# A change to a kernel

A Trainium2 kernel in raw Bass for eight cores. Each change is traced through the code before it is run; then its result is given, and at the end why.

## The inputs

From the reference program:

~~~python
D_MODEL = 1024
BATCH = 8
SEQ = 2048
DEPTH = 1
N_MEM = 256
CONV_DIM = 512
CONV_WIDTH = 31
N_HEADS = 8
N_KV_HEADS = 2
HEAD_DIM = 64
WINDOW = 128
BLOCK = 128
N_MEM_HEADS = 4
MEM_HEAD_DIM = 128
N_BUCKETS = 32
MAX_DISTANCE = 128
N_BRANCHES = 3
D_FF = int(math.ceil(8 * D_MODEL / 3 / 256)) * 256
DEEPNORM_ALPHA = (2 * DEPTH) ** 0.25
DEEPNORM_BETA = (8 * DEPTH) ** -0.25
LN_EPS = 1e-5
NEG_INF = -1e30
ATTN_Q_DIM = N_HEADS * HEAD_DIM
KV_DIM = N_KV_HEADS * HEAD_DIM
MEM_DIM = N_MEM_HEADS * MEM_HEAD_DIM
IN_WIDTHS = (2 * CONV_DIM, ATTN_Q_DIM, KV_DIM, KV_DIM, MEM_DIM, N_BRANCHES * D_MODEL)
IN_DIM = sum(IN_WIDTHS)
kernel_name = "hybrid_conv_window_gqa_memory_encoder"
def setup_inputs(seed: int = 0) -> dict:
    key = jax.random.key(seed)
    ks = jax.random.split(key, 24)
    f32 = jnp.float32
    L = DEPTH
    def nrm(k, shape, scale):
        return jax.random.normal(k, shape, f32) * scale
    beta = DEEPNORM_BETA
    return {
        "x": nrm(ks[0], (BATCH, SEQ, D_MODEL), 1.0),
        "mem": nrm(ks[1], (BATCH, N_MEM, D_MODEL), 1.0),
        "rel_bias": nrm(ks[2], (N_BUCKETS, N_HEADS), 0.5),
        "w_in": nrm(ks[3], (L, D_MODEL, IN_DIM), D_MODEL ** -0.5),
        "b_gate": nrm(ks[4], (L, N_BRANCHES * D_MODEL), 0.1),
        "conv_dw_w": nrm(ks[5], (L, CONV_WIDTH, CONV_DIM), CONV_WIDTH ** -0.5),
        "conv_dw_b": nrm(ks[6], (L, CONV_DIM), 0.02),
        "conv_ln_g": 1.0 + nrm(ks[7], (L, CONV_DIM), 0.02),
        "conv_ln_b": nrm(ks[8], (L, CONV_DIM), 0.02),
        "w_conv_out": nrm(ks[9], (L, CONV_DIM, D_MODEL), beta * CONV_DIM ** -0.5),
        "attn_sink": nrm(ks[10], (L, N_HEADS), 0.5),
        "w_attn_out": nrm(ks[11], (L, ATTN_Q_DIM, D_MODEL), beta * ATTN_Q_DIM ** -0.5),
        "w_mem_kv": nrm(ks[12], (L, D_MODEL, 2 * MEM_DIM), D_MODEL ** -0.5),
        "w_mem_out": nrm(ks[13], (L, MEM_DIM, D_MODEL), beta * MEM_DIM ** -0.5),
        "w_o": nrm(ks[14], (L, D_MODEL, D_MODEL), beta * D_MODEL ** -0.5),
        "ln1_g": 1.0 + nrm(ks[15], (L, D_MODEL), 0.02),
        "ln1_b": nrm(ks[16], (L, D_MODEL), 0.02),
        "w_ffn_in": nrm(ks[17], (L, D_MODEL, 2 * D_FF), D_MODEL ** -0.5),
        "w_ffn_out": nrm(ks[18], (L, D_FF, D_MODEL), beta * D_FF ** -0.5),
        "ln2_g": 1.0 + nrm(ks[19], (L, D_MODEL), 0.02),
        "ln2_b": nrm(ks[20], (L, D_MODEL), 0.02),
    }
~~~

## The kernel

This version passes the check below. Parts that the changes do not touch are left out, as marked.

~~~python
import math
import numpy as np
import concourse.bass as bass
import concourse.mybir as mybir
from concourse.bass_utils import run_bass_kernel_spmd
F32 = mybir.dt.float32
BF16 = mybir.dt.bfloat16
I32 = mybir.dt.int32
ALU = mybir.AluOpType
AF = mybir.ActivationFunctionType
D = 1024
T = 2048
NMEM = 256
IN_DIM = 5376
DFF = 2816
ALPHA = 2.0 ** 0.25
LN_EPS = 1e-5
KB = 1024
UW = T + 48
ORDER = (
    "wawawaawwawaaaawaawawwtamwawamtwwcmwaawuamcwtwcwawcmawcmmamcwawawcautwccamcuaacutwtwawmacmamwuwac"
    "cwcacwamccawwatwctwwacaagwaucwwacccaogmaggggcmoagacawgmccamtamgagcwoumcucwwcatwumcgacaawgcwmcaucc"
# ... lines 23 to 28 stand in the diff
        self.sem, self.n, self.by = nc.alloc_semaphore(name), 0, by
    def count(self, step):
        self.n += self.by
        self[step] = (self.sem, self.n)
        return self[step]
class Queue:
    def __init__(self, eng):
        self.eng, self.reached = eng, {}
    def wait_ge(self, sem, value):
        if self.reached.get(id(sem), 0) < value:
            self.reached[id(sem)] = value
            self.eng.wait_ge(sem, value)
class Plan:
# ... lines 42 to 46 left out
        self.bank, self.room, self.full, self.drained, self.behind = {}, {}, {}, {}, {}
# ... lines 48 to 51 left out
    def add(self, *step):
        self.steps.append(step)
        self.behind[step] = self.tail
        return step
# ... lines 56 to 76 left out
        self.drained[step] = (self.drained_sem[b], self.drained_n[b])
# ... lines 78 to 84 left out
def make_plan(nc):
    p = Plan(nc)
    sig = {}
    def signal(name, by=1):
        sig[name] = Signal(nc, name, by)
# ... lines 90 to 100 left out
    xsum = signal("token_sums")
# ... lines 102 to 113 left out
    have_u, taps_due = set(), []
# ... lines 115 to 126 left out
        at, cached[0] = cached[0], min(22, cached[0] + n)
# ... lines 128 to 168 left out
    def scores(n, kb):
# ... lines 170 to 175 left out
        freed[s] = prob_end.get(r)
# ... lines 177 to 203 left out
    def straight(items):
        for f in items:
# ... lines 206 to 234 left out
    for at, g in ((-12, lambda: xsum_step(0, 0)), (-9, lambda: xsum_step(0, 1)), (-6, lambda: wsum_step(1, 0)),
                  (-3, lambda: xsum_step(0, 2))):
# ... lines 237 to 272 left out
    tiles = [("V", i, "wide") for i in range(5)] + [("gb", i, gb_end[i]) for i in (3, 2, 1, 4)]
# ... lines 274 to 367 left out
        at = p.tail
        unit(3, 0, b, [lambda: wsum_step(3, b + 1, at)] if b < 2 else [])
    p.add("LOADWO")
    for tb in range(2):
        p.add("X", tb)
    w1sum = signal("ffn_weight_sums")
    st = signal("row_squares")
    mean = signal("row_means")
    var = signal("row_variance_terms")
    rs = signal("row_rstd")
    ln1 = signal("ln1_rows")
    x1b = signal("ln1_rows_bf16")
# ... lines 380 to 395 stand in the diff
        unit(3, 1, b, [lambda: fold_w1(b)] if b < 2 else [])
    tail = held.pop()
    uth.count(p.add("TH12", tail))
    gated(("GT12", tail), tail, 0, 1, ("O12", tail), place["P6", tail])
    ends = {"wide": wide_end, "dp2": dp2_end, "gates": p.tail, "merged": gsum["GT12", tail]}
    w1_end[2] = w1_end[3] = ends["gates"]
    p.add("X", 2)
    p.add("LN1T", 1)
    for tb in range(3, 16):
        p.add("X", tb)
        if tb == 5:
            load_w1(2)
    load_w1(3)
# ... lines 409 to 423 left out
    def lines(t, lo, hi):
        if lo <= t - 3 < hi:
            x1b.count(p.add("LNB", t - 3))
        if lo <= t - 4 < hi:
            p.fill(p.add("XT", t - 4))
        if lo <= t < hi:
            st.count(p.add("LNQ", t))
            rows_small(t)
        if lo <= t - 4 < hi:
            s = p.add("XTE", t - 4)
            p.drain(s, p.bank["XT", t - 4])
    def rows(t, lo, hi):
        if lo <= t - 2 < hi:
            scale(t - 2)
        if lo <= t - 1 < hi:
            center(t - 1)
    def chain(t, lo, hi):
        store_rows()
        lines(t, lo, hi)
        rows(t, lo, hi)
    def token_sums(P):
        for i in range(4):
            fsum.count(p.add("FSUM", P, i))
    T_end = {}
    begun = set()
    silu12 = []
    def f1(u, prev, fill=lambda: None, part=None, extra=lambda: None):
        new = u is not None and ("A1", u) not in begun
        if u is not None:
            load_w1(u + 2)
            up, n = u % 2, u % 22 // 2 % 2
            key = ("u",) if up else ("g", n)
        if new:
# ... lines 457 to 459 left out
            freed[s] = T_end.get((key, 0))
        if prev is not None:
# ... lines 462 to 465 left out
            freed[s] = T_end.get("22")
# ... lines 467 to 474 left out
        if prev is not None:
# ... lines 476 to 478 left out
            extra()
            fill()
        if part == "head":
            return
        if u is not None and ("A6", u) not in begun:
# ... lines 484 to 488 left out
            freed[s] = T_end.get((key, 1))
            if not up:
                silu.count(s)
        if prev is not None:
            s = p.add("A4", prev)
# ... lines 494 to 497 left out
            else:
                silu.count(s)
                freed[s] = T_end.get("21")
            fill()
            s = p.add("A3", prev)
            p.fill(s, onto=z)
            w1_end[prev % 4] = p.full[s]
# ... lines 505 to 512 left out
        if u is not None and part is None:
            fold_w1(u + 2)
    for tb in range(16):
        if tb == 15:
            ends["ffn"] = p.tail
            f1(0, None, part="head")
        p.fill(p.add("WO", tb), 2)
        if tb == 15:
            f1(0, None, part="second")
        s = p.add("WOH", tb)
        p.bank[s] = p.bank["WO", tb]
        p.full[s] = p.full["WO", tb]
        p.tail = p.full[s]
        if tb == 13:
            token_sums(0)
        s = p.add("LNH", tb)
        p.drain(s, p.bank["WO", tb], 2)
        if tb == 7:
            fold_w1(2)
# ... lines 532 to 535 left out
    for u in range(22):
        t = 10 + u // 2
        load_w1(u + 2)
        store_rows()
        f1(u, u - 1 if u else None, extra=(lambda: rows(t, 8, 16)) if u % 2 else lambda: None)
# ... lines 541 to 544 left out
    def f2_part(tb, n):
        i = got.get(tb, 0)
# ... lines 547 to 554 left out
    def drain_f1(u, tb):
        f1(None, u, lambda: f2_part(tb, 5))
    ln2r = signal("ln2_rows")
    form = signal("w2_sums")
    asum = signal("ffn_activation_sums")
    vr2 = signal("ln2_variance")
    part2 = signal("ln2_scaled")
    cent = signal("ln2_centered")
    def load_hb(tb):
        p.add("HB", tb)
    def small(tb):
        vr2.count(p.add("L2S", tb))
        rs.count(("L2S", tb))
    def center2(tb):
        cent.count(p.add("L2C", tb))
# ... lines 570 to 577 stand in the diff
            f2_part(tb, at - got.get(tb, 0))
            f()
        f2_part(tb, 44)
# ... lines 581 to 632 stand in the diff
    def square(tb, h):
        st.count(p.add("PQ", tb, h))
    def pair_row(tb, i, parts):
        ln2r.count(p.add("PR", tb, i, parts))
        p.add("OSTP", tb, i, parts)
    def pair_rows(tb, parts=1):
        return ([lambda i=i: cent.count(p.add("PC", tb, i, parts)) for i in range(parts)] +
                [lambda i=i: pair_row(tb, i, parts) for i in range(parts)])
    def f2_pair(tb, todo, counts):
        last = tb == 14
        a, b = tb, tb + 1
        def filler(i):
            for _ in range(counts[i]):
                if todo:
                    todo.pop(0)()
# ... lines 648 to 671 left out
        product("B6", x, keep=True)
# ... lines 673 to 676 left out
        if not last:
# ... lines 678 to 682 left out
            product("B4", x)
        else:
            p3()
            filler(4)
            stats2(a)
            cent.count(p.add("PC", a, 0, 1))
            p7()
            s = p.add("B8", tb)
            p.drain(s, x)
            part2.count(p.add("PA", a))
            ln2r.count(("PA", a))
            p.add("OSTP", a, 0, 1)
            product("B4")
        square(b, 0)
        while todo:
# ... lines 698 to 704 stand in the diff
    f2_pair(14, todo, counts)
    for f in pair_rows(15, 2):
        f()
    return p, sig, place, freed, ends
def build_nc():
    nc = bass.Bass("TRN2", target_bir_lowering=False)
    def din(name, shape):
        return nc.dram_tensor(name, list(shape), F32, kind="ExternalInput").ap()
    x_d = din("x", [T, D])
    xt_d = din("xt", [128, 4, 8, 512])
    memt_d = din("memt", [128, 8, NMEM])
    rbp_d = din("rbp", [32, 8])
    sinkp_d = din("sinkp", [1, 8])
# ... lines 718 to 729 left out
    w_o_d = din("w_o", [128, 8, D])
    w_f1_d = din("w_f1", [22, 128, 4, 4, 128])
    w_f2_d = din("w_f2", [128, 22, D])
    ln1_d = din("ln1", [2, D])
    ln2_d = din("ln2", [2, D])
    out_d = nc.dram_tensor("out", [T, D], F32, kind="ExternalOutput").ap()
# ... lines 736 to 738 left out
    y_d = nc.dram_tensor("y_scratch", [T, D], F32, kind="Internal").ap()
    ARENA = nc.alloc_sbuf_tensor("arena", [128, int(203.75 * KB) // 2], BF16)
    def V(kb, shape, dt=BF16, p0=0):
        esz = 2 if dt == BF16 else 4
        n = 1
        for s in shape[1:]:
            n *= s
        off = int(round(kb * KB))
        a = ARENA[p0:p0 + shape[0], off // 2: off // 2 + (n * esz) // 2]
        if dt != BF16:
            a = a.bitcast(dt)
        if len(shape) >= 3:
            names = "abcdefg"[:len(shape) - 1]
            pat = "p (" + " ".join(names) + ") -> p " + " ".join(names)
            a = a.rearrange(pat, **{nm: shape[i + 1] for i, nm in enumerate(names[:-1])})
        return a
# ... lines 755 to 810 left out
    geb = V(149, [8, 512])
    Brev = V(155.75, [128, 8, 384])
    merged = [V(54, [128, 2, T]), V(116.5, [128, 2, T]), V(124.5, [128, 2, T]), V(132.5, [128, 2, T])]
    wgs = [V(o, [128, 3, 4, 4, 128]) for o in (32, 175.75)]
    wos = [V(48, [128, 3, 4, 256]), V(187.75, [128, 3, 4, 256])]
    gb = [V(44 + 2 * i, [128, 512], F32) for i in range(2)] + [V(62 + 2 * i, [128, 512], F32) for i in range(3)]
    wide = [V(o, [128, 512], F32) for o in (168.5, 170.5, 197.75, 199.75, 201.75)]
    WSLOT = ((0, 1), (3, 2))
    xh = xT.rearrange("p (q i) k t -> p q i k t", q=2)
    SG = [V(140.5, [128, 3, 4, 512]), V(156.5, [128, 3, 4, 512])]
    WS = {(dp, b): V(o, [128, 3, 4, 128]) for dp, at in ((1, (152.5, 172.5, 193.75)), (2, (152.5, 172.5, 193.75)), (3, (48, 172.5, 51)))
          for b, o in enumerate(at)}
    w_o_sb = V(140.5, [128, 8, D])
# ... lines 824 to 830 stand in the diff
    T1 = {0: V(11, [128, 5, 512]), 5: V(66, [128, 2, 512]), 7: V(168.5, [128, 4, 512])}
    T2 = V(156.5, [128, 11, 512])
    T4 = V(174.5, [128, 11, 512])
    SP = [V(32 + 8.25 * i, [128, 3, 11, 128]) for i in range(2)]
    J0, J1 = V(116.5, [128, 20, 1024]), V(54, [128, 2, 1024])
    SA = V(156.5, [128, 3, 4, 512])
    x1b = [V(62 + 2 * i, [128, D]) for i in range(3)]
    w2 = [V(68 + 2 * j, [128, D]) for j in range(22)]
    actT = [V(116.5 + 2 * j, [128, 1024]) for j in range(20)] + [V(54, [128, 1024]), V(56, [128, 1024])]
    w1s = [V(o, [128, 7, 4, 128]) for o in (32, 39, 46, 186.5)]
    TU = [V(168.5 + 2 * i, [128, 512], F32) for i in range(3)]
    TG = [V(174.5 + 2 * i, [128, 512], F32) for i in range(6)]
    junk = V(201.75, [128, D])
    def tile(at):
        return (wide if at[0] == "V" else gb)[at[1]]
    def halves(P, A):
        return [A[:, P, i, 4 * j:4 * j + 4, :] for i in range(2) for j in range(2)]
    def unit_parts(u):
        n = u % 22 // 2 % 2
# ... lines 850 to 857 stand in the diff
    L, H = slice(0, 512), slice(512, 1024)
    def w2_blocks(lo, hi):
        return [W2[:, 11 * k + lo:11 * k + hi, 512 * n:512 * n + 512] for k in range(2) for n in range(2)]
    p, sig, place, freed, ends = make_plan(nc)
    full, drained, room, bank, behind = p.full, p.drained, p.room, p.bank, p.behind
    landed = {}
    def lands(sem, *keys, n=1):
        for key in keys:
            landed_n[id(sem)] = landed_n.get(id(sem), 0) + 16 * n
            landed[key] = (sem, landed_n[id(sem)])
    landed_n = {}
    bias_in, small_in = nc.alloc_semaphore("bias_in"), nc.alloc_semaphore("small_in")
    lands(bias_in, "bias", n=2)
    lands(small_in, "small", n=5)
    block_in = [nc.alloc_semaphore(f"block_in{i}") for i in range(16)]
    row_in = [nc.alloc_semaphore(f"row_in{i}") for i in range(16)]
    for i in range(8):
        lands(block_in[i], ("glu", i // 2, i % 2))
        lands(block_in[8 + i], ("xt", i // 2, i % 2))
    for i in range(16):
        lands(row_in[i], ("u", i // 4, i % 4), ("x", i), ("y", i))
    for name in ("wq", "wkv", "wqm", "memt", "wmk0", "wmk1", "bias_out", "bias_rev", "wo", "ln1t0", "ln1t1", "ln2t0", "ln2t1"):
        lands(nc.alloc_semaphore(name + "_in"), name)
    taps_in = [nc.alloc_semaphore(f"taps_in{i}") for i in range(3)]
    for i in range(16):
        lands(taps_in[i % 3], ("taps", i), n=4)
    wg_in = [[nc.alloc_semaphore(f"wg_in{r}{b}") for b in range(3)] for r in range(2)]
    wout_in = [nc.alloc_semaphore(f"wout_in{r}") for r in range(2)]
    for dp in range(4):
        for b in range(3):
            lands(wg_in[dp % 2][b], ("wg", dp, b), n=1 if dp else 4)
        lands(wout_in[dp % 2], ("wout", dp), n=1 if dp else 3)
    cache_in = nc.alloc_semaphore("w1_cached")
    lands(cache_in, "w1_cached", n=sum(s[0] == "CACHE" for s in p.steps))
    w1_in = [nc.alloc_semaphore(f"w1_in{i}") for i in range(4)]
    for u in range(44):
        lands(w1_in[u % 4], ("w1", u))
    w2_in = [nc.alloc_semaphore(f"w2_in{i}") for i in range(11)]
    for i in range(11):
        lands(w2_in[i], ("w2", i), n=2)
    hb_in = [nc.alloc_semaphore(f"hb_in{i}") for i in range(8)]
# ... lines 899 to 905 stand in the diff
    for name in ("ident_f", "eps", "msk", "ones", "pads", "vones", "vm_ones"):
        consts.count(name)
    tables = Signal(nc, "tables")
    for name in ("ident", "ident4", "bgate", "cvec", "geb", "taps", "expB"):
        tables.count(name)
    sinks = Signal(nc, "sinks")
    sinks.count("esink")
    dve_step = nc.alloc_semaphore("dve_step")
    act_step = nc.alloc_semaphore("act_step")
    pool_step = nc.alloc_semaphore("pool_step")
    def tensor_program():
        pe = Queue(nc.tensor)
# ... lines 918 to 948 left out
        for s in p.steps:
# ... lines 950 to 1104 left out
            elif kind in ("P1", "P2", "P3", "P4", "P5", "P6", "P7"):
# ... lines 1106 to 1109 left out
                xs = sig["token_sums"]
# ... lines 1111 to 1157 left out
            elif kind in ("A1", "A2", "A3", "A4", "A5", "A6", "A7"):
                u = at[0]
                P, W = u // 22, w1s[u % 4]
# ... lines 1161 to 1163 left out
                if kind == "A1":
                    pe.wait_ge(*landed["w1", u])
                    for tb in range(8 * P, 8 * P + 8):
# ... lines 1167 to 1170 left out
                elif kind == "A6":
                    pe.wait_ge(*sig["ffn_weight_sums"]["W1SUM", u])
                    pe.wait_ge(*fs["FSUM", P, 1])
                    product(s, lambda j: W[:, 6, j, :], lambda j: SA[:, 1, j, :], 4, False)
                elif kind == "A5":
                    pe.wait_ge(*fs["FSUM", P, 0])
                    product(s, lambda j: W[:, 4, j, :], lambda j: SA[:, 0, j, :], 4, True)
                elif kind == "A7":
                    pe.wait_ge(*fs["FSUM", P, 2])
                    product(s, lambda j: W[:, 5, j, :], lambda j: S3[:, j, :], 4, False)
                elif kind == "A4":
                    product(s, lambda j: W[:, 1, j, :], lambda j: A22[:, j, :], 4, False)
                else:
                    pe.wait_ge(*fs["FSUM", P, 3])
                    product(s, lambda j: W[:, 2, j, :], lambda j: SA[:, 2, j, :], 4, False)
            elif kind == "F2":
                tb, lo, hi = at
                b = bank["F2", tb]
                c0, hh = (tb % 8) * 128, tb % 8 // 4
                if tb % 8:
                    order = [(half, j) for half in range(2) for j in range(22)]
                else:
                    order = [(half, j) for js in (range(20), range(20, 22)) for half in range(2) for j in js]
                for half, j in order[lo:hi]:
                    if j == 0:
                        for sem, n in room["F2", tb]:
                            pe.wait_ge(sem, n)
                    pe.wait_ge(*landed["w2", j // 2])
                    acts_ready(pe, tb // 8, j, hh)
                    ins = mm(ps[:, b + half, :], actT[j][:, c0:c0 + 128], w2[j][:, half * 512:(half + 1) * 512], j == 0, j == 21)
                if hi == 44:
                    ins.then_inc(full["F2", tb][0], 1)
# ... lines 1203 to 1223 stand in the diff
                elif kind == "B7":
                    pe.wait_ge(*sums["ASUM", tb, 3])
                    product(s, lambda j: actT[j][:, c], lambda j: T3[:, j], 11, False)
                elif kind == "B3":
# ... lines 1228 to 1234 stand in the diff
        done = sig["ffn_activations"]
        if j % 2 == 0:
            q.wait_ge(*(drained["A4", up] if half else done["A2", up]))
        else:
            q.wait_ge(*(done[("A3", up), 22] if half else done["A3", up]))
    def scalar_program():
        act = Queue(nc.scalar)
        steps_n = [0]
        def step(ins):
            steps_n[0] += 1
            ins.then_inc(act_step, 1)
            return act_step, steps_n[0]
        def evacuate(s, dst, src):
# ... lines 1248 to 1250 left out
        def free(s):
            if freed[s] == "wide":
                act.wait_ge(*ends["wide"])
# ... lines 1254 to 1257 left out
        act.wait_ge(*landed["small"])
        nc.scalar.activation(esink8[:], esink8[:], AF.Exp).then_inc(sinks.sem, 1)
        junk_last = None
        for s in p.steps:
# ... lines 1262 to 1351 left out
            elif kind == "SILUT":
                act.wait_ge(*ends["gates"])
                act.wait_ge(*consts["eps"])
                nc.scalar.activation(dnt[:, 0, 0:1], eps_t[:, 0:1], AF.Silu)
            elif kind == "LNQ":
                tb = at[0]
                act.wait_ge(*drained["LNH", tb])
                act.wait_ge(*ends["gates"])
                act.wait_ge(*ends["merged"])
# ... lines 1361 to 1363 left out
            elif kind == "LNS":
                tb = at[0]
                mv, sm = mvt[:, tb % 4, :], hsum[:, 0, tb:tb + 1]
                nc.scalar.activation(mv[:, 0:1], sm, AF.Identity, scale=1.0 / D).then_inc(sig["row_means"].sem, 1)
                nc.scalar.activation(mv[:, 1:2], sm, AF.Square, scale=1.0 / D)
                act.wait_ge(*sig["row_squares"]["LNQ", tb])
                nc.scalar.activation(mv[:, 3:4], stt[:, tb % 4, 1:2], AF.Identity, bias=eps_t[:, 1:2],
                                     scale=1.0 / D).then_inc(sig["row_variance_terms"].sem, 1)
            elif kind == "LNB":
                tb = at[0]
                act.wait_ge(*sig["ln1_rows"]["LNR", tb])
                if tb < 3:
                    act.wait_ge(*ends["merged"])
# ... lines 1377 to 1388 left out
            elif kind in ("A1", "A6", "A7"):
# ... lines 1390 to 1394 left out
                if u < 3:
                    act.wait_ge(*ends["gates"])
                    act.wait_ge(*ends["merged"])
# ... lines 1398 to 1401 left out
            elif kind == "S12":
                buf = unit_parts(at[0])[1]
                act.wait_ge(*drained["A3", at[0]])
                nc.scalar.activation(buf, buf, AF.Silu).then_inc(sig["silu"].sem, 1)
            elif kind == "A4" and at[0] % 2 == 0:
# ... lines 1407 to 1413 left out
            elif kind == "L2Q":
                tb = at[0]
                act.wait_ge(*drained["L2H", tb])
                nc.scalar.activation(junk, HB[tb], AF.Square, accum_out=stt[:, tb % 4, 1:2]).then_inc(sig["row_squares"].sem, 1)
            elif kind == "PQ":
                tb, h = at
                c = H if h else L
                act.wait_ge(*drained[square_after(tb, h)])
                if junk_last:
                    act.wait_ge(*junk_last)
                nc.scalar.activation(junk[:, c], HB[tb][:, c], AF.Square,
                                     accum_out=stt[:, tb % 4, 1 + h:2 + h]).then_inc(sig["row_squares"].sem, 1)
                junk_last = sig["row_squares"][s]
            elif kind == "PA":
                tb = at[0]
                act.wait_ge(*sig["ln2_centered"]["PC", tb, 0, 1])
# ... lines 1430 to 1436 stand in the diff
        dve = Queue(nc.vector)
        steps_n = [0]
        def step(ins):
            steps_n[0] += 1
            ins.then_inc(dve_step, 1)
            return dve_step, steps_n[0]
        def tt(out, a, b, op):
            return nc.vector.tensor_tensor(out=out, in0=a, in1=b, op=op)
        def stt_(out, a, scalar, b, op0, op1, total=None):
            return nc.vector.scalar_tensor_tensor(out=out, in0=a, scalar=scalar, in1=b, op0=op0, op1=op1, accum_out=total)
        def ts(out, a, s1, s2, op0, op1=None):
            if op1 is None:
# ... lines 1449 to 1454 left out
        def fold(raw, sums, last):
            B, S = (a.rearrange("p s k c -> p s (k c)") for a in (raw, sums))
            t = step(tt(S[:, 0:2, :], B[:, 1:3, :], B[:, 0:2, :], ALU.subtract))
            dve.wait_ge(*t)
            t = step(tt(S[:, 2, :], B[:, 2, :], S[:, 0, :], ALU.subtract))
            dve.wait_ge(*t)
            tt(B[:, 1, :], B[:, 3, :], S[:, 2, :], ALU.subtract).then_inc(last, 1)
        def token_sum(A, S, i, last):
            A11, A12, A21, A22 = A
            out, a, b = ((S[:, 0], A21, A22), (S[:, 1], S[:, 0], A11), (A21, A11, A21), (S[:, 2], A12, S[:, 1]))[i]
# ... lines 1465 to 1475 left out
        dve.wait_ge(*landed["small"])
# ... lines 1477 to 1479 left out
        for s in p.steps:
# ... lines 1481 to 1487 left out
            elif kind == "BIAS":
                dve.wait_ge(*drained[s])
                dve.wait_ge(*landed["small"])
# ... lines 1491 to 1634 left out
            elif kind == "XSUM":
# ... lines 1636 to 1638 left out
                else:
                    dve.wait_ge(*sig["token_sums"]["XSUM", Q, 1 if i == 3 else 0])
                token_sum(halves(Q, xh), SG[Q], i, sig["token_sums"].sem)
# ... lines 1642 to 1663 left out
                dve.wait_ge(*full[o])
                if kind == "GT21":
                    dve.wait_ge(*drained["P4", at[0]])
                else:
                    dve.wait_ge(*sig["gate_tanh"]["TH" + kind[2:], at[0]])
                stt_(buf, buf, 1.0, ps[:, bank[o], :], ALU.add, ALU.mult).then_inc(drained[s][0], 1)
            elif kind == "W1SUM":
                u = at[0]
                dve.wait_ge(*landed["w1", u])
                fold(w1s[u % 4][:, 0:4], w1s[u % 4][:, 4:7], sig["ffn_weight_sums"].sem)
            elif kind == "FSUM":
                P, i = at
                if i == 0:
# ... lines 1677 to 1683 stand in the diff
                            dve.wait_ge(*landed["y", tb])
                            dve.wait_ge(*sig["ln1_rows_bf16"]["LNB", tb])
                else:
                    dve.wait_ge(*sig["ln1_token_sums"]["FSUM", P, 1 if i == 3 else 0])
                token_sum(halves(P, x1T), SA, i, sig["ln1_token_sums"].sem)
            elif kind == "LNH":
                tb = at[0]
                dve.wait_ge(*full["WO", tb])
                dve.wait_ge(*landed["x", tb])
                stt_(X1[tb], X1[tb], 2.0 * ALPHA, bank2(bank["WO", tb]), ALU.mult, ALU.add,
                     hsum[:, 0, tb:tb + 1]).then_inc(drained[s][0], 1)
            elif kind == "LNC":
                tb = at[0]
# ... lines 1697 to 1713 left out
                dve.wait_ge(*full[s])
                dve.wait_ge(*drained["A7", u])
                add_bank(unit_parts(u)[2], s)
            elif kind == "A4" and at[0] % 2:
                u = at[0]
                dve.wait_ge(*full[s])
                dve.wait_ge(*drained["A4", u - 1])
                dve.wait_ge(*ends["ffn"])
                tt(actT[u % 22 // 2 * 2][:, 512:1024], ps[:, bank[s], :], unit_parts(u - 1)[3], ALU.mult).then_inc(drained[s][0], 1)
            elif kind == "A3":
                u = at[0]
                dve.wait_ge(*full[s])
# ... lines 1726 to 1761 stand in the diff
                    dve.wait_ge(*done["ASUM", tb, 1 if i < 4 else 2])
                out, x, y = ((S[:, 0, 0:9], J0[:, 0:9, b], J0[:, 11:20, b]), (S[:, 0, 9:11], J0[:, 9:11, b], J1[:, :, b]),
                             (S[:, 1], S[:, 0], J0[:, 0:11, a]), (J0[:, 0:11, b], J0[:, 0:11, a], J0[:, 0:11, b]),
                             (S[:, 2, 0:9], J0[:, 11:20, a], S[:, 1, 0:9]), (S[:, 2, 9:11], J1[:, :, a], S[:, 1, 9:11]))[i]
                tt(out, x, y, ALU.add if i < 2 else ALU.subtract).then_inc(done.sem, 1)
            elif kind == "L2H":
                tb = at[0]
                dve.wait_ge(*full["F2", tb])
                dve.wait_ge(*landed["hb", tb])
                stt_(HB[tb], HB[tb], ALPHA, bank2(bank["F2", tb]), ALU.mult, ALU.add, hsum[:, 1, tb:tb + 1]).then_inc(drained[s][0], 1)
            elif kind == "L2S":
                tb = at[0]
                st, mv = stt[:, tb % 4, :], mvt[:, tb % 4, :]
                dve.wait_ge(*sig["row_squares"]["L2Q", tb])
                t = step(ts(mv[:, 0:1], hsum[:, 1, tb:tb + 1], 1.0 / D, None, ALU.mult))
# ... lines 1777 to 1779 left out
                stt_(mv[:, 1:2], st[:, 1:2], 1.0 / D, mv[:, 1:2], ALU.mult, ALU.subtract).then_inc(sig["ln2_variance"].sem, 1)
            elif kind == "L2C":
# ... lines 1782 to 1785 left out
                stt_(HB[tb], HB[tb], mvt[:, tb % 4, 0:1], ln2t[0], ALU.subtract, ALU.mult).then_inc(sig["ln2_centered"].sem, 1)
            elif kind == "L2R":
# ... lines 1788 to 1790 left out
                stt_(HB[tb], HB[tb], rs16[:, 16 + tb:17 + tb], ln2t[1], ALU.mult, ALU.add).then_inc(sig["ln2_rows"].sem, 1)
            elif kind in ("B1", "B2", "B3", "B4", "B5", "B6", "B7", "B8"):
                tb = at[0]
                a, b = tb, tb + 1
                X, c = HB[a if kind in ("B1", "B2", "B6", "B3") else b], L if kind in ("B1", "B2", "B4", "B8") else H
                first = kind in ("B1", "B5", "B6", "B8") or (kind == "B4" and tb < 14)
                sums = {"B2": hsum[:, 1, a:a + 1], "B3": mvt[:, a % 4, 3:4], "B7": mvt[:, b % 4, 3:4], "B4": hsum[:, 1, b:b + 1]}
                of = ("B7", tb) if kind == "B8" else s
                dve.wait_ge(*full[of])
                if first:
                    dve.wait_ge(*landed["hb", b if kind in ("B5", "B4", "B8") else a])
                else:
                    dve.wait_ge(*drained[{"B2": "B1", "B3": "B6", "B7": "B5", "B4": "B8"}[kind], tb])
                stt_(X[:, c], X[:, c], ALPHA if first else 1.0, ps[:, bank[of], :], ALU.mult, ALU.add,
                     sums.get(kind)).then_inc(drained[s][0], 1)
            elif kind == "PS":
# ... lines 1807 to 1810 left out
                t = step(ts(mv[:, 0:1], hsum[:, 1, tb:tb + 1], mv[:, 3:4], 1.0 / D, ALU.add, ALU.mult))
# ... lines 1812 to 1816 left out
                t5 = step(ts(st[:, 3:4], st[:, 1:2], st[:, 2:3], 1.0 / D, ALU.add, ALU.mult))
# ... lines 1818 to 1820 left out
            elif kind == "PC":
                tb, i, parts = at
                n = D // parts
                c = slice(i * n, i * n + n)
                dve.wait_ge(*var_t["m", tb])
                stt_(HB[tb][:, c], HB[tb][:, c], mvt[:, tb % 4, 0:1], ln2t[0][:, c], ALU.subtract, ALU.mult).then_inc(
                    sig["ln2_centered"].sem, 1)
            elif kind == "PR":
                tb, i, parts = at
                n = D // parts
                c = slice(i * n, i * n + n)
                dve.wait_ge(*sig["row_rstd"]["PS", tb])
                dve.wait_ge(*sig["ln2_centered"]["PC", tb, i, parts])
                stt_(HB[tb][:, c], HB[tb][:, c], rs16[:, 16 + tb:17 + tb], ln2t[1][:, c], ALU.mult, ALU.add).then_inc(
                    sig["ln2_rows"].sem, 1)
# ... lines 1836 to 1845 stand in the diff
        def step(ins):
            steps_n[0] += 1
            ins.then_inc(pool_step, 1)
            return pool_step, steps_n[0]
        def load(key, dst, src):
            nc.gpsimd.dma_start(out=dst, in_=src).then_inc(landed[key][0], 16)
        def load_glu(c, i):
            load(("glu", c, i), wglu[:, c, i], w_glu_d[:, c, i])
        def load_xt(k):
            for h in range(2):
                load(("xt", k, h), xT[:, k, 4 * h:4 * h + 4, :], xt_d[:, k, 4 * h:4 * h + 4, :])
        def power(out, v):
            return nc.gpsimd.tensor_tensor(out=out, in0=v, in1=eps_t[:, 2:3], op=ALU.pow)
# ... lines 1859 to 1886 left out
        for s in p.steps:
# ... lines 1888 to 1918 left out
            elif kind == "CACHE":
                lo, hi = at
                pool.wait_ge(*behind[s])
                load("w1_cached", w1b_d[lo:hi], w_f1_d[lo:hi])
# ... lines 1923 to 1961 left out
            elif kind == "A2" and at[0] % 2:
# ... lines 1963 to 1965 left out
                pool.wait_ge(*ends["ffn"])
                nc.gpsimd.tensor_tensor(out=actT[u % 22 // 2 * 2][:, 0:512], in0=unit_parts(u)[0], in1=unit_parts(u - 1)[0],
                                        op=ALU.mult).then_inc(sig["ffn_activations"].sem, 1)
            elif kind == "A3" and at[0] % 2:
# ... lines 1970 to 1973 left out
                pool.wait_ge(*sig["silu"]["A4", u - 1])
                pool.wait_ge(*ends["ffn"])
                nc.gpsimd.tensor_tensor(out=j[:, 512:1024], in0=up[2], in1=gate[2], op=ALU.mult).then_inc(sig["ffn_activations"].sem, 1)
                pool.wait_ge(*drained[s])
                pool.wait_ge(*sig["silu"]["S12", u - 1])
                nc.gpsimd.tensor_tensor(out=j[:, 0:512], in0=up[1], in1=gate[1], op=ALU.mult).then_inc(sig["ffn_activations"].sem, 1)
            elif kind == "PA":
                tb = at[0]
                pool.wait_ge(*sig["ln2_scaled"][s])
                nc.gpsimd.tensor_tensor(out=HB[tb], in0=HB[tb], in1=ln2t[1], op=ALU.add).then_inc(sig["ln2_rows"].sem, 1)
    def sync_program():
        sp = Queue(nc.sync)
# ... lines 1986 to 1989 left out
        move("small", rv, relvalid_d.partition_broadcast(8).rearrange("p a b -> p (a b)"))
        move("small", bgate[:], bgate_d)
        move("small", dwsc[:], dwsc_d)
        move("small", cvec[:], cvec_d)
        move("small", esink8[:], sinkp_d.partition_broadcast(128).rearrange("p a b -> p (a b)"))
        for s in p.steps:
            kind, *at = s
            if kind == "BIAS":
                sp.wait_ge(*tables["geb"])
                move("bias_out", gexp_d.ap(), geb)
            elif kind == "GLUA":
                k, c = at
                lo = 512 * k + (32 if k else 0)
                hi = 512 * k + (544 if k < 3 else UW - 512 * 3)
                sp.wait_ge(*drained[s])
                sp.wait_ge(*consts["pads"])
                move(("u", k, c), u_d.ap()[:, c, lo:hi], U0[:, c, lo:hi])
            elif kind == "TAPS":
                i = at[0]
                k, c = divmod(i, 4)
                if i > 2:
                    sp.wait_ge(*full["CONV", (i - 3) // 4, (i - 3) % 4])
                sp.wait_ge(*landed["bias_out"])
                sp.wait_ge(*tables["taps"])
                for kk in range(max(k - 1, 0), min(k + 2, 4)):
                    sp.wait_ge(*landed["u", kk, c])
# ... lines 2016 to 2018 left out
            elif kind == "LN1T":
                i = at[0]
                sp.wait_ge(*ends["gates" if i else "dp2"])
                if i:
                    sp.wait_ge(*ends["merged"])
                move(f"ln1t{i}", ln1t[:, i, :], bass.AP(ln1_d.tensor, D * i, [[0, 128], [1, D]]))
            elif kind == "LN2T":
                i = at[0]
                sp.wait_ge(*ends["pass1"])
                sp.wait_ge(*landed["y", 15])
                sp.wait_ge(*sig["ln1_rows_bf16"]["LNB", 15])
                move(f"ln2t{i}", ln2t[i], bass.AP(ln2_d.tensor, D * i, [[0, 128], [1, D]]))
            elif kind == "W1":
                u = at[0]
                if u < 2:
                    sp.wait_ge(*ends["dp2"])
                    if u:
                        sp.wait_ge(*max(v for q, v in sig["gate_sum"].items() if q[0] == "OUT"))
                elif u < 4:
                    sp.wait_ge(*ends["gates"])
# ... lines 2039 to 2044 stand in the diff
                tb = at[0]
                sp.wait_ge(*(behind[s] if tb < 2 else ends["gates"]))
                if tb > 2:
                    sp.wait_ge(*ends["merged"])
                move(("x", tb), X1[tb], x_d[tb * 128:(tb + 1) * 128, :])
            elif kind == "XST":
                tb = at[0]
                sp.wait_ge(*sig["ln1_rows"]["LNR", tb])
                move(("y", tb), y_d[tb * 128:(tb + 1) * 128, :], X1[tb])
            elif kind == "HB":
                tb = at[0]
                sp.wait_ge(*landed["y", tb])
                if tb == 0:
                    sp.wait_ge(*landed["y", 15])
                    sp.wait_ge(*sig["ln1_rows_bf16"]["LNB", 15])
                elif tb == 1:
                    sp.wait_ge(*ends["ffn"])
# ... lines 2062 to 2071 stand in the diff
                sp.wait_ge(*sig["ln2_rows"]["L2R", tb])
                move(s, out_d[tb * 128:(tb + 1) * 128, :], HB[tb])
            elif kind == "OSTP":
                tb, i, parts = at
                n = D // parts
                c = slice(i * n, i * n + n)
                sp.wait_ge(*sig["ln2_rows"][("PA", tb) if tb == 14 else ("PR", tb, i, parts)])
                move(s, out_d[tb * 128:(tb + 1) * 128, c], HB[tb][:, c])
        for sem in out_in:
            sp.wait_ge(sem, landed_n[id(sem)])
    tensor_program()
    scalar_program()
    vector_program()
# ... lines 2085 to 2150 left out
~~~

## The check

Each version is built for the chip and then run in the instruction-level simulator with its race detector on. The run must end, and the outputs must be finite and agree with the reference within bounds. A version can fail by a data race, a semaphore race, a deadlock, NaN or inf, wrong values, a read of memory that it has not written, or a refusal by the build. The simulator fills memory that was never written with NaN and refuses most reads of bytes that still belong to an earlier tile.

## Change 1, to the kernel above

~~~diff
--- before.py
+++ after.py
@@ -23,6 +23,8 @@
     "awkwacatmacaaakwwaawacctcwkwcacmctwacckaawaamwamcwkaummuaccmacktuawaamwacckcaaaawkaacatwbmauwmaam"
     "taauauaaaaaaaa"
 )
+PAIRS = (3, 5, 10, 12, 14)
+HB_HOME = (0, 1, 2, 0, 7, 1, 2, 0, 1, 2, 0, 3, 4, 5, 6, 7)
 class Signal(dict):
     def __init__(self, nc, name, by=1):
         super().__init__()
@@ -380,16 +382,16 @@
     fsum = signal("ln1_token_sums")
     silu = signal("silu")
     act_done = signal("ffn_activations")
-    w1_seen = set(range(2))
+    w1_seen, held_back = set(range(2)), {22}
     w1_end = {}
     def load_w1(u):
-        if u < 44 and u not in w1_seen:
+        if u < 44 and u not in w1_seen and u not in held_back:
             w1_seen.add(u)
             s = p.add("W1", u)
             freed[s] = w1_end.get(u % 4)
     folded = set()
     def fold_w1(u):
-        if u < 44 and u not in folded:
+        if u < 44 and u not in folded and u not in held_back:
             folded.add(u)
             w1sum.count(p.add("W1SUM", u))
     for b in range(3):
@@ -570,8 +572,8 @@
     def scale2(tb):
         ln2r.count(p.add("L2R", tb))
         p.add("OST", tb)
-        if tb < 7:
-            load_hb(tb + 3)
+        if tb < 3:
+            load_hb((3, 5, 6)[tb])
     def f2_block(tb, hooks={}):
         cuts = sorted((44 - at, f) for at, f in hooks.items())
         for at, f in cuts:
@@ -581,52 +583,13 @@
         s = p.add("L2H", tb)
         p.drain(s, p.bank["F2", tb], 2)
         st.count(p.add("L2Q", tb))
-        if tb == 9:
-            return [lambda: small(tb), lambda: center2(tb), lambda: scale2(tb)]
-        small(tb)
-        if tb == 7:
-            return lambda: (center2(tb), scale2(tb))
-        center2(tb)
-        scale2(tb)
-    def w2_sum(name, lo, hi):
-        form.count(p.add(name, lo, hi))
-    drain_f1(21, 0)
-    ends["pass1"] = p.full["A3", 21]
-    load_w1(24)
-    load_w1(25)
-    for i in range(2):
-        p.add("LN2T", i)
-    token_sums(1)
-    for tb in range(3):
-        load_hb(tb)
-    for tb in range(8):
-        rows7 = f2_block(tb, {24: lambda: f1(22, None, part="head"), 8: lambda: f1(22, None, part="second")} if tb == 7 else {})
-        if tb in (1, 2):
-            fold_w1(23 + tb)
-        if 2 <= tb <= 4:
-            w2_sum("T3", 4 * (tb - 2), min(11, 4 * (tb - 1)))
-        if 5 <= tb <= 6:
-            w2_sum("T1", *((0, 5), (5, 7))[tb - 5])
-    for u in range(22, 44):
-        f1(u, u - 1 if u > 22 else None, extra=rows7 if u == 23 else lambda: None)
-        if u == 32:
-            load_hb(10)
-    drain_f1(43, 8)
-    ends["pass2"] = p.full["A3", 43]
-    for tb in range(11, 16):
-        load_hb(tb)
-    w2_sum("T1", 7, 11)
-    w2_sum("T2", 0, 6)
-    w2_sum("T2", 6, 11)
+        return [lambda: small(tb), lambda: center2(tb), lambda: scale2(tb)]
+    def w2_sum(name, lo, hi, P):
+        form.count(p.add(name, lo, hi, P))
     def act_sum(tb, i):
         asum.count(p.add("ASUM", tb, i))
     def act_sums(tb):
         return [lambda i=i: act_sum(tb, i) for i in range(6)]
-    for f in act_sums(10):
-        f()
-    f2_block(8)
-    w2_sum("T4", 0, 6)
-    todo = f2_block(9) + [lambda: w2_sum("T4", 6, 11)]
     def stats2(tb):
         vr2.count(p.add("PS", tb))
         rs.count(("PS", tb))
@@ -698,7 +661,55 @@
             todo.pop(0)()
         stats2(b)
         ends["pair", tb] = p.tail
+    def w2_sums(name, P):
+        cuts = {"T3": (0, 4, 8, 11), "T1": (0, 5, 7, 11), "T2": (0, 6, 11), "T4": (0, 6, 11)}[name]
+        return [lambda lo=lo, hi=hi: w2_sum(name, lo, hi, P) for lo, hi in zip(cuts, cuts[1:])]
+    def do(items):
+        for f in items:
+            f()
     counts = (1, 1, 2, 1, 2, 2)
+    drain_f1(21, 0)
+    ends["pass1"] = p.full["A3", 21]
+    for i in range(2):
+        p.add("LN2T", i)
+    for tb in (0, 1, 2, 4):
+        load_hb(tb)
+    T1, T2 = w2_sums("T1", 0), w2_sums("T2", 0)
+    do(w2_sums("T3", 0))
+    do(T1[:1] + f2_block(0) + T1[1:])
+    do(T2[:1] + f2_block(1) + act_sums(3)[:1])
+    todo = T2[1:] + act_sums(3)[1:3] + f2_block(2) + act_sums(3)[3:] + w2_sums("T4", 0) + act_sums(5)
+    do(todo[:3])
+    f2_pair(3, todo[3:], counts)
+    todo = pair_rows(3) + [lambda: load_hb(7)] + pair_rows(4)
+    w1_end[2] = p.full["B4", 3]
+    f2_pair(5, todo, counts)
+    held_back.clear()
+    w1_end[0] = w1_end[1] = p.full["B4", 5]
+    load_w1(22)
+    load_w1(24)
+    load_w1(25)
+    for i in range(2):
+        fsum.count(p.add("FSUM", 1, i))
+    fold_w1(22)
+    do(pair_rows(5))
+    load_hb(8)
+    fsum.count(p.add("FSUM", 1, 2))
+    fsum.count(p.add("FSUM", 1, 3))
+    rows7 = f2_block(7, {24: lambda: f1(22, None, part="head"), 8: lambda: f1(22, None, part="second")})
+    rows7[0]()
+    late = {23: pair_rows(6) + [lambda: load_hb(9)], 24: rows7[1:]}
+    for u in range(22, 44):
+        f1(u, u - 1 if u > 22 else None, extra=lambda: do(late.get(u, [])))
+        if u == 32:
+            load_hb(10)
+    drain_f1(43, 8)
+    ends["pass2"] = p.full["A3", 43]
+    for tb in range(11, 16):
+        load_hb(tb)
+    do(w2_sums("T1", 1)[2:] + w2_sums("T2", 1) + act_sums(10))
+    do(f2_block(8) + w2_sums("T4", 1)[:1])
+    todo = f2_block(9) + w2_sums("T4", 1)[1:]
     for tb in (10, 12):
         f2_pair(tb, todo + act_sums(tb + 2), counts)
         todo = pair_rows(tb) + pair_rows(tb + 1)
@@ -824,7 +835,7 @@
     ln1t = V(193.75, [128, 2, D], F32)
     ln2t = [ln1t[:, i, :] for i in range(2)]
     X1 = [V(o, [128, D], F32) for o in (8, 12, 156.5, 160.5)] + [V(68 + 4 * i, [128, D], F32) for i in range(12)]
-    HB = [V((112, 58, 62)[tb % 3], [128, D], F32) for tb in range(11)] + [V(o, [128, D], F32) for o in (16, 20, 24, 28, 48.5)]
+    HB = [V((112, 58, 62, 16, 20, 24, 28, 48.5)[HB_HOME[tb]], [128, D], F32) for tb in range(16)]
     x1T = V(0, [128, 2, 2, 8, 512])
     W2 = V(68, [128, 22, D])
     T3 = V(0, [128, 11, 512])
@@ -850,8 +861,8 @@
         return TU if u % 2 else [TG[n], TG[2 + n], TG[4], TG[5]]
     def x1_halves(u):
         return halves(u // 22, x1T)
-    def hb_home(tb):
-        return tb % 3 if tb < 11 else tb - 8
+    def rows_out(tb):
+        return ("OSTP", tb, 0, 1) if tb in PAIRS or tb - 1 in PAIRS else ("OST", tb)
     def pair_cols(tb):
         c0 = (tb % 8) * 128
         return slice(c0, c0 + 128), slice(c0 + 128, c0 + 256)
@@ -899,7 +910,7 @@
     out_in = [nc.alloc_semaphore(f"out_in{i}") for i in range(3)]
     for s in p.steps:
         if s[0] == "HB":
-            lands(hb_in[hb_home(s[1])], ("hb", s[1]))
+            lands(hb_in[HB_HOME[s[1]]], ("hb", s[1]))
         if s[0] in ("OST", "OSTP"):
             lands(out_in[s[1] % 3], s)
     consts = Signal(nc, "constants")
@@ -1203,21 +1214,22 @@
             elif kind[0] == "B" and kind[1] in "1234567":
                 tb = at[0]
                 a, c = pair_cols(tb)
-                S = SP[tb // 2 % 2]
+                S, P = SP[PAIRS.index(tb) % 2], tb // 8
                 sums, fm = sig["ffn_activation_sums"], sig["w2_sums"]
                 wait_room(s)
                 if kind == "B1":
-                    for j in range(22):
-                        acts_ready(pe, 1, j, tb % 8 // 4)
+                    for t in (tb, tb + 1):
+                        for j in range(22):
+                            acts_ready(pe, P, j, t % 8 // 4)
                     product(s, lambda j: actT[j][:, a], lambda j: w2[j][:, L], 11, True)
                 elif kind == "B2":
                     product(s, lambda j: actT[11 + j][:, a], lambda j: w2[11 + j][:, L], 11, True)
                 elif kind == "B6":
-                    pe.wait_ge(*fm["T2", 6, 11])
+                    pe.wait_ge(*fm["T2", 6, 11, P])
                     pe.wait_ge(*sums["ASUM", tb, 2])
                     product(s, lambda j: S[:, 1, j], lambda j: T2[:, j], 11, False)
                 elif kind == "B5":
-                    pe.wait_ge(*fm["T1", 7, 11])
+                    pe.wait_ge(*fm["T1", 7, 11, P])
                     pe.wait_ge(*sums["ASUM", tb, 1])
                     T1j = [T1[0][:, j] for j in range(5)] + [T1[5][:, j] for j in range(2)] + [T1[7][:, j] for j in range(4)]
                     product(s, lambda j: S[:, 0, j], lambda j: T1j[j], 11, True)
@@ -1228,7 +1240,7 @@
                     pe.wait_ge(*sums["ASUM", tb, 5])
                     product(s, lambda j: S[:, 2, j], lambda j: w2[11 + j][:, H], 11, False)
                 else:
-                    pe.wait_ge(*fm["T4", 6, 11])
+                    pe.wait_ge(*fm["T4", 6, 11, P])
                     product(s, lambda j: actT[11 + j][:, c], lambda j: T4[:, j], 11, tb == 14)
     def acts_ready(q, P, j, half):
         up = 22 * P + j // 2 * 2 + 1
@@ -1430,7 +1442,7 @@
                 act.wait_ge(*sig["row_rstd"]["PS", tb])
                 nc.scalar.activation(HB[tb], HB[tb], AF.Identity, scale=rs16[:, 16 + tb:17 + tb]).then_inc(sig["ln2_scaled"].sem, 1)
     def square_after(tb, h):
-        if tb % 2 == 0:
+        if tb in PAIRS:
             return ("B3" if h else "B2", tb)
         return ("B7" if h else "B4", tb - 1)
     def vector_program():
@@ -1677,7 +1689,7 @@
                     for tb in range(8 * P, 8 * P + 8):
                         dve.wait_ge(*drained["XTE", tb])
                     if P:
-                        dve.wait_ge(*ends["pass1"])
+                        dve.wait_ge(*full["B6", 5])
                     else:
                         dve.wait_ge(*ends["gates"])
                         for tb in range(4):
@@ -1726,36 +1738,35 @@
                 dve.wait_ge(*drained["A6", u])
                 add_bank(unit_parts(u)[1], s)
             elif kind == "T1":
-                lo, hi = at
+                lo, hi, P = at
                 B11, B12, B21, B22 = w2_blocks(lo, hi)
                 w2_ready(dve)
-                if lo == 7:
-                    pass2_done(dve)
+                pass_done(dve, P)
                 tt(T1[lo], B12, B11, ALU.subtract).then_inc(sig["w2_sums"].sem, 1)
             elif kind == "T3":
-                lo, hi = at
+                lo, hi, P = at
                 B11, B12, B21, B22 = w2_blocks(lo, hi)
                 w2_ready(dve)
                 dve.wait_ge(*ends["pass1"])
                 tt(T3[:, lo:hi, :], B22, B12, ALU.subtract).then_inc(sig["w2_sums"].sem, 1)
             elif kind == "T2":
-                lo, hi = at
+                lo, hi, P = at
                 B11, B12, B21, B22 = w2_blocks(lo, hi)
-                dve.wait_ge(*sig["w2_sums"]["T3", 8, 11])
+                pass_done(dve, P)
+                dve.wait_ge(*sig["w2_sums"]["T3", 8, 11, 0])
                 tt(T2[:, lo:hi, :], T3[:, lo:hi, :], B11, ALU.add).then_inc(sig["w2_sums"].sem, 1)
             elif kind == "T4":
-                lo, hi = at
+                lo, hi, P = at
                 B11, B12, B21, B22 = w2_blocks(lo, hi)
-                dve.wait_ge(*sig["w2_sums"]["T2", 6, 11])
+                dve.wait_ge(*sig["w2_sums"]["T2", 6, 11, P])
                 tt(T4[:, lo:hi, :], B21, T2[:, lo:hi, :], ALU.subtract).then_inc(sig["w2_sums"].sem, 1)
             elif kind == "ASUM":
                 tb, i = at
                 a, b = pair_cols(tb)
-                S = SP[tb // 2 % 2]
+                S = SP[PAIRS.index(tb) % 2]
                 done = sig["ffn_activation_sums"]
                 if i == 0:
-                    if tb < 14:
-                        pass2_done(dve)
+                    pass_done(dve, tb // 8)
                     if tb == 14:
                         dve.wait_ge(*ends["pair", 10])
                 if i > 1:
@@ -1836,10 +1847,11 @@
     def w2_ready(q):
         for i in range(11):
             q.wait_ge(*landed["w2", i])
-    def pass2_done(q):
-        q.wait_ge(*ends["pass2"])
-        q.wait_ge(*sig["ffn_activations"]["A3", 43])
-        q.wait_ge(*drained["A4", 43])
+    def pass_done(q, P):
+        u = 22 * P + 21
+        q.wait_ge(*ends["pass2" if P else "pass1"])
+        q.wait_ge(*sig["ffn_activations"]["A3", u])
+        q.wait_ge(*drained["A4", u])
     def gpsimd_program():
         pool = Queue(nc.gpsimd)
         steps_n = [0]
@@ -2039,6 +2051,8 @@
                     sp.wait_ge(*ends["merged"])
                 else:
                     sp.wait_ge(*freed[s])
+                    if u == 22:
+                        sp.wait_ge(*landed[rows_out(4)])
                 sp.wait_ge(*landed["w1_cached"])
                 move(("w1", u), w1s[u % 4][:, 0:4], w1b_d[u % 22])
             elif kind == "X":
@@ -2062,10 +2076,15 @@
                 elif tb == 2:
                     for i in (13, 14, 15):
                         sp.wait_ge(*full["XT", i])
+                elif tb == 4:
+                    sp.wait_ge(*ends["pass1"])
                 elif tb < 11:
-                    sp.wait_ge(*landed["OST", tb - 3])
+                    sp.wait_ge(*landed[rows_out(max(t for t in range(tb) if HB_HOME[t] == HB_HOME[tb]))])
+                elif tb == 15:
+                    pass_done(sp, 1)
+                    sp.wait_ge(*landed[rows_out(4)])
                 else:
-                    pass2_done(sp)
+                    pass_done(sp, 1)
                 move(("hb", tb), HB[tb], y_d[tb * 128:(tb + 1) * 128, :])
             elif kind == "OST":
                 tb = at[0]
~~~

### Trace

1. Diff, in order.
 - `PAIRS` and `HB_HOME` are new tables.
 - `held_back = {22}` stops `load_w1(22)` and `fold_w1(22)` for a time.
 - `scale2` loads HB 3, 5, 6 after rows 0, 1, 2.
 - The second half of the plan is rebuilt: pairs 3 and 5 run in pass 0, the w2 sums carry P, `w1_end[2]`, `w1_end[0]` and `w1_end[1]` are set by hand, and FSUM 1 moves after pair 5.
 - `HB` addresses go through `HB_HOME`; `rows_out` names the store of a row; `hb_in` is indexed by home.
 - PE: `S = SP[PAIRS.index(tb) % 2]`, and acts_ready takes two row blocks. `square_after` tests `PAIRS`.
 - DVE: FSUM 1 waits `full["B6", 5]`; T1..T4 and ASUM use `pass_done`.
 - SP: W1 22 waits `landed[rows_out(4)]`; HB gets new waits.

2. Addresses (KB per partition).
 - `SP[i]` is `32 + 8.25*i`, with 3*11*128*2 = 8448 bytes: SP[0] = 32..40.25, SP[1] = 40.25..48.5. Each third is 2.75, so SP[1][:, 2] = 45.75..48.5.
 - `w1s` holds 7*4*128*2 = 7168 bytes: slot 0 = 32..39, slot 1 = 39..46, slot 2 = 46..53, slot 3 = 186.5..193.5.
 - Home 7 is 48.5..52.5.
 - x1T is 0..32, with the pass-0 half at 0..16. T3 is 0..11, T1[0] 11..16, T1[5] 66..68.
 - T2 is 156.5..167.5 and SA 156.5..168.5. T1[7] is 168.5..172.5 over TU; T4 is 174.5..185.5 over TG.

3. HB homes. Can a load land on a row still in use? HB 3 (home 0) waits OST 0, HB 5 OST 1, HB 6 OST 2, HB 7 the store of row 3 (max t below 7 with home 0), HB 8 row 5, HB 9 row 6, HB 10 row 7. Each store is added to the SP order before its load: for example `late[23]` is `pair_rows(6)` followed by `load_hb(9)`. HB 15 (home 7) waits `pass_done` and the store of row 4. HB 4 waits `ends["pass1"]`, the end of A3 21, after which no pass-0 user of w1s[2] remains. Homes are in order.

4. T2 against SA. FSUM 1 writes SA over T2 while pair 5 may still read T2? `dve.wait_ge(*full["B6", 5])` covers the last T2 reader on PE, and through the PE waits also T4 for P=0, which reads T2 on DVE: PE waits `fm["T4", 6, 11, P]` at B4 3, before it issues B6 5. T4 and T1[7] are overwritten by TG and TU only after the A1 22 products, which PE issues after B4 5; the Trainium skill's TensorE page says matmuls complete in program order. Closed.

5. Kept sums. `w2_sums("T1", 1)[2:]` recomputes only (7, 11). Are T1[0], T1[5] and T3 intact in pass 1? They lie at 11..16, 66..68 and 0..11. The new homes end at 66 (62..66) or start at 16, and x1T's pass-1 half starts at 16. They survive, and `fm["T1", 7, 11, P]` is signalled for both P.

6. Weight reloads. After `held_back.clear()`, slots 0 and 1 wait `full["B4", 5]`. That covers SP[0] and all of SP[1] below 46, since B4 is the last product of the pair. Slot 2 differs: `w1_end[2] = p.full["B4", 3]` is set before `f2_pair(5, ...)`, and `load_w1(22)` puts `freed[s] = w1_end.get(u % 4)`, 22 % 4 = 2. So W1 22 waits for B4 of pair 3, plus `landed[rows_out(4)]` = ("OSTP", 4, 0, 1).

7. What does W1 22 write? `move(("w1", u), w1s[u % 4][:, 0:4], ...)`: 4*4*128*2 = 4096 bytes, 46..50. This covers HB[4] from 48.5 and also SP[1] at 46..48.5. Pair 5 has `PAIRS.index(5) % 2` = 1, so SP[1] is its sum buffer. B3 reads `S[:, 2, j]` for j 0..10 at 45.75..48.5; j = 1 starts at 46. Ten of the eleven blocks are overwritten. Does anything order B3 5 before the DMA?

8. First candidate: the store of row 4. It waits `ln2_rows` of ("PR", 4, 0, 1), a DVE step in pair 5's todo. That todo is PC 3, PR 3, `load_hb(7)`, PC 4, PR 4, and the counts are (1, 1, 2, 1, 2, 2), so PR 4 goes out at filler index 3. In the printed tail branch, `p3()` is followed by `filler(4)`, so B3 comes at the `if not last` branch and fillers 0..3 most naturally come before it. The non-last lines around p3 are left out; on this reading PR 4 precedes the B3 5 drain on DVE. PR 4 itself waits only `row_rstd` of PS 4 and `ln2_centered`, both from pair 3's row data, with nothing from pair 5.

9. Second candidate: SP's own queue. Ahead of W1 22 stand OSTP 3, HB 7 and OSTP 4. HB 7 waits the store of row 3; none waits on a pair-5 product. `landed["w1_cached"]` concerns the DRAM copy. Being added to the plan after `f2_pair(5)` gives no order across engines. No wait reaches B3 5.

10. The DVE writes of SP[1][:, 2] (ASUM 5, i = 4 and 5) precede PR 4 on DVE, and PR 4's semaphore leads to OSTP 4, so that write pair is better placed. The remaining conflict is the DMA write of 46..48.5 against the PE read by B3 5. If the DMA lands first, B3 would use raw weights as activation sums, so values would also be at risk; the missing order stands either way.

11. Remaining places. W1 24 and 25 wait B4 5. `fold_w1(22)` writes 50..53 after the landing, behind row 4's store. `pass_done` names u = 21 or 43, both with A3 and A4 steps. No cycle shows: OSTP 4 does not depend on anything SP issues later. Row-statistics slots go by tb % 4, and row 3 is finished before row 7.

12. Weighing. The homes, T2/SA and the kept sums hold. The certain gap is slot 2's release, set to B4 of pair 3 although its lower 2.5 KB belong to pair 5's SP[1]. Only hidden placement of B3 before filler 3 could order it, and the tail branch speaks against that. The forecast is an unordered access between W1 22's DMA and B3 5, reported as a data race before any value is compared.

Verdict before the run: it fails with a data race (chance of passing: 12 in 100).

### Result

The version failed with a data race.

~~~text
RaceCondition: Single-core race (core 0)
WRITE(arena) without proper synchronization with prior op READ(arena) which is PE instruction #4479, but this WRITE is only synchronized with PE instructions through #4466. The current op is SDMA packets on HWDGE queue of SP (qSPDynamicHW) engines 0,1,2,3,4,5,6,7,8,9,10,11,12,13,14,15 (#160 on engine 0).
Prior Instruction I-5436 :  PE Matmult out=[dt.float32@ps_set+2560:[[4096, 128], [1, 512]]] in=[dt.bfloat16@arena_set+47616:[[104320, 128], [1, 512]], dt.bfloat16@arena_set+23552:[[104320, 128], [1, 128]]] start_tensor_calc=False stop_tensor_calc=False tile_size=(128, 128) tile_position=(0, 0) 
Current Instruction I-11524 :  SP DMACopy out=[dt.bfloat16@arena_set+23552:[[104320, 128], [1, 2048]]] in=[dt.bfloat16@w1_bf16_cache_set:[[2048, 128], [1, 2048]]] queue=qSPDynamicHW mode=Copy oob_is_err=True cce_op=AluOpType.bypass single_packet=False ant_dge_precooked=True  update:S[w1_in2]+=16
~~~

## Trying a fix

Steps 7 and 9 found it: 23552 elements is 46 KB, where the `W1` 22 DMA starts and `S[:, 2, 1]` lies, read by `B3` 5 as PE #4479. `w1_end[2]` names pair 3, so the release must name pair 5, as slots 0 and 1 do.

~~~diff
--- before.py
+++ after.py
@@ -683,8 +683,7 @@
     f2_pair(3, todo[3:], counts)
     todo = pair_rows(3) + [lambda: load_hb(7)] + pair_rows(4)
-    w1_end[2] = p.full["B4", 3]
     f2_pair(5, todo, counts)
     held_back.clear()
-    w1_end[0] = w1_end[1] = p.full["B4", 5]
+    w1_end[0] = w1_end[1] = w1_end[2] = p.full["B4", 5]
     load_w1(22)
     load_w1(24)
~~~

`B4` 5 follows `B3` 5 on PE, so its completion count covers every read of SP[1], and through the PE waits also the ASUM 5 writes. The store of row 4 still guards HB[4]. No cycle arises: pair 5 needs nothing that SP issues after W1 22. No space or count changes. The remaining risk is a second race in the rebuilt plan, hidden by this first message, likely at a left-out wait. Chance of passing: 77 in 100.

The patched version passed the check.

The run confirms that waiting for `B4` 5 closes the reported race and that no second fault shows under the check; the patched version was not run on a chip. The patch cures the fault, since SP now waits before it issues the DMA. It gives up the load of W1 22 beside the later part of pair 5. `B3` 5 is the only product of pair 5 that reads the third of SP[1] under slot 2, so the wait is at least one product longer than that read needs; how many more products stand between it and `B4` 5 is in the lines left out.

## Why change 1 failed

The rule comes from the code's shared addresses and the message: the bytes that a load writes may be released only when waits or explicit drains order the load after every earlier engine read and write of them, in whichever pair the alternating buffer falls.

Before the change no pair ran until pass 2 was over. The first ASUM of a pair stood behind `pass2_done`, so the sum buffers and the pass-2 loads into the same bytes never met. A chip is exposed too: the Trainium skill's DMA page says that DMA engines do not wait on semaphores, so the issuing sequencer must wait. Actual corruption would depend on timing (not run).

The trace in hindsight. Steps 6 to 9 decided it and hold. Step 8 leaned on left-out lines for B3's place after filler 3; the reported race agrees with its reading that row 4's store gives no order after B3 5.

Step 1 is false in "T1..T4 and ASUM use `pass_done`": only T1, T2 and ASUM call it; T3 waits `ends["pass1"]` and T4 waits the last T2 sum. Nothing in the verdict rests on this.

Step 5 is false in "The new homes end at 66 (62..66) or start at 16": homes also lie at 112..116, 58..62 and 48.5..52.5. Its conclusion stands. Step 11 is incomplete in "`fold_w1(22)` writes 50..53": `fold` also writes `B[:, 1, :]`, 47..48 in slot 2. In the patched version that write too comes after B4 5, through the landing of W1 22.

To carry over. When a plan reorder releases a weight slot by a hand-set end, compute in bytes which alternating buffer overlaps that slot, and check that the release is ordered after the last pair that uses those bytes.
